# A change to a kernel

A Trainium2 kernel in Tile. Each change is traced through the code before it is run; then its result is given, and at the end why.

## The inputs

From the reference program:

~~~python
D_MODEL = 1024
BATCH = 1
SEQ = 512
DEPTH = 2
CHUNK = 64
Q_BLOCK = 128
EPS = 1e-6
ML_HEADS = 4
ML_HD = 256
ML_W = ML_HEADS * ML_HD
ML_CONV = 4
GLA_HEADS = 4
GLA_DK = 64
GLA_DV = 128
GLA_WK = GLA_HEADS * GLA_DK
GLA_W = GLA_HEADS * GLA_DV
GLA_RANK = 16
GLA_TAU = 16.0
DSA_HEADS = 4
DSA_HD = 128
DSA_W = DSA_HEADS * DSA_HD
IDX_HEADS = 8
IDX_DIM = 64
TOPK_MAX = 256
REL_BUCKETS = 32
REL_MAX_DIST = 128
D_MIX = ML_W + GLA_W + DSA_W
COLUMN_LAYOUT = (
    ('ml_q', ML_W), ('ml_k', ML_W), ('ml_v', ML_W), ('ml_o', ML_W), ('ml_z', ML_W),
    ('ml_i', ML_HEADS), ('ml_f', ML_HEADS),
    ('gla_q', GLA_WK), ('gla_k', GLA_WK), ('gla_v', GLA_W), ('gla_a', GLA_RANK), ('gla_r', GLA_W),
    ('dsa_q', DSA_W), ('dsa_k', DSA_W), ('dsa_v', DSA_W), ('dsa_z', DSA_W),
    ('idx_q', IDX_HEADS * IDX_DIM), ('idx_k', IDX_DIM), ('idx_w', IDX_HEADS),
)
N_IN = sum(width for _, width in COLUMN_LAYOUT)
kernel_name = 'hybrid_mlstm_gla_dsa_block'
def setup_inputs(seed: int = 0) -> dict:
    key = jax.random.key(seed)
    ks = jax.random.split(key, 16)
    f32 = jnp.float32
    def nrm(k, shape, scale):
        return jax.random.normal(k, shape, f32) * scale
    x = nrm(ks[0], (BATCH, SEQ, D_MODEL), 1.0)
    norm_g = 1.0 + nrm(ks[1], (DEPTH, D_MODEL), 0.02)
    w_in = nrm(ks[2], (DEPTH, D_MODEL, N_IN), D_MODEL ** -0.5)
    ml_conv_w = nrm(ks[3], (DEPTH, ML_CONV, 2 * ML_W), ML_CONV ** -0.5)
    ml_conv_b = nrm(ks[4], (DEPTH, 2 * ML_W), 0.02)
    ml_b_i = nrm(ks[5], (DEPTH, ML_HEADS), 0.1)
    ml_b_f = jnp.linspace(3.0, 6.0, ML_HEADS, dtype=f32)[None, :] + nrm(ks[6], (DEPTH, ML_HEADS), 0.1)
    ml_norm_g = 1.0 + nrm(ks[7], (DEPTH, ML_W), 0.02)
    gla_w_a = nrm(ks[8], (DEPTH, GLA_RANK, GLA_WK), GLA_RANK ** -0.5)
    gla_b_a = nrm(ks[9], (DEPTH, GLA_WK), 0.02)
    gla_norm_g = 1.0 + nrm(ks[10], (DEPTH, GLA_W), 0.02)
    dsa_q_g = 1.0 + nrm(ks[11], (DEPTH, DSA_HD), 0.02)
    dsa_k_g = 1.0 + nrm(ks[12], (DEPTH, DSA_HD), 0.02)
    w_out = nrm(ks[13], (DEPTH, D_MIX, D_MODEL), D_MIX ** -0.5)
    rel_bias = nrm(ks[14], (REL_BUCKETS, DSA_HEADS), 0.2)
    return {'x': x, 'norm_g': norm_g, 'w_in': w_in, 'ml_conv_w': ml_conv_w, 'ml_conv_b': ml_conv_b,
            'ml_b_i': ml_b_i, 'ml_b_f': ml_b_f, 'ml_norm_g': ml_norm_g, 'gla_w_a': gla_w_a,
            'gla_b_a': gla_b_a, 'gla_norm_g': gla_norm_g, 'dsa_q_g': dsa_q_g, 'dsa_k_g': dsa_k_g,
            'w_out': w_out, 'rel_bias': rel_bias}
def setup_inputs(seed=0):
    import zlib
    import numpy as np
    out = dict(_drawn_inputs(seed))
    spreads = {}
    factors = {'ml_conv_b': 7.647,
     'ml_b_i': 64.0,
     'ml_norm_g': 4.67,
     'gla_b_a': 8.0,
     'gla_norm_g': 7.009,
     'dsa_q_g': 8.0,
     'dsa_k_g': 8.0,
     'rel_bias': 19.316}
    for name, (base, spread) in spreads.items():
        noise = np.random.default_rng([zlib.crc32(name.encode()), seed]).standard_normal(out[name].shape)
        drawn = base * np.exp(spread * noise) if base else spread * noise
        out[name] = jnp.asarray(drawn.astype(out[name].dtype))
    for name, factor in factors.items():
        out[name] = (out[name] * factor).astype(out[name].dtype)
    return out
~~~

## The kernel

This version passes the check below. Parts that the changes do not touch are left out, as marked.

~~~python
import math
from contextlib import ExitStack
import numpy as np
import concourse.bass as bass
import concourse.tile as tile
from concourse import mybir
from concourse._compat import with_exitstack
F32 = mybir.dt.float32
F32R = mybir.dt.float32r
U8 = mybir.dt.uint8
BF16 = mybir.dt.bfloat16
AF = mybir.ActivationFunctionType
OP = mybir.AluOpType
AX = mybir.AxisListType
PSUM = bass.MemoryType.PSUM
DRAM = bass.MemoryType.DRAM
S = 512
D = 1024
DEPTH = 2
NB = S // 128
KT = D // 128
EPS = 1e-6
N_IN = 9312
BUCKETS = 32
OFF = dict(ml_q=0, ml_k=1024, ml_v=2048, ml_o=3072, ml_z=4096, ml_i=5120, ml_f=5124,
# ... lines 26 to 28 left out
LEVELS = (64, 32, 16, 8, 4, 2, 1)
AHEAD_LEVELS = 3
RELW = 640
NEG_INADM = -3.0e38
NEG_TAKEN = -3.3e38
NEG_CUT = -3.2e38
NEG_MASK = -1.0e30
def shape_constants():
    ident = np.eye(128, dtype=np.float32)
    s = np.arange(128)[:, None]
    l = np.arange(128)[None, :]
    lev = np.zeros((128, len(LEVELS), 128), np.float32)
    for i, h in enumerate(LEVELS):
        lev[:, i, :] = (s // (2 * h) == l // (2 * h)) & (s % (2 * h) < h) & (l % (2 * h) >= h)
    rel = np.arange(RELW) - 512
    n = np.abs(rel)
# ... lines 45 to 50 left out
    onehot = (bucket[None, :] == np.arange(BUCKETS)[:, None]).astype(np.float32)
    return {"c_ident": ident, "c_lev": lev, "c_onehot": onehot}
HALVES = (slice(0, 64), slice(64, 128))
MISC = (("idx_k", 64, 0), ("gla_a", 16, 64), ("ml_i", 4, 96), ("ml_f", 4, 100), ("idx_w", 8, 104))
def group_order():
    order = []
    def cols(name, g=0):
        order.append(("in", OFF[name] + 256 * g))
    def out(q):
        order.append(("out", 512 * q, 0))
        order.append(("out", 512 * q, 512))
    def unit(kind, g):
        if kind == "dsa":
            for n in ("dsa_q", "dsa_k", "dsa_v"):
                cols(n, g)
        else:
            for n in ML_ORDER:
                cols(n, g)
    def steps(plan):
        for step in plan:
            if step[0] == "close":
                for g in range(2):
                    cols(step[1], step[2] + g)
                out(step[3])
            else:
                unit(*step)
    cols("gla_v", 0)
# ... lines 78 to 85 left out
ML_ORDER = ("ml_o", "ml_q", "ml_k", "ml_v")
PLAN = (("ml", 0), ("ml", 1), ("ml", 2), ("close", "ml_z", 0, 0), ("ml", 3), ("close", "gla_r", 0, 2), ("dsa", 0), ("dsa", 1), ("close", "ml_z", 2, 1), ("close", "dsa_z", 0, 3))
def pack_weights(w_in, w_out):
    order = group_order()
    pack = np.zeros((DEPTH, len(order), 128, 2048), w_in.dtype)
    for layer in range(DEPTH):
        for i, spec in enumerate(order):
            dst = pack[layer, i]
            if spec[0] == "in":
                w = w_in[layer, :, spec[1]:spec[1] + 256]
                dst.reshape(128, KT, 256)[:] = w.reshape(KT, 128, 256).transpose(1, 0, 2)
            elif spec[0] == "gqk":
                d = dst.reshape(128, KT, 2, 128)
                for b, name in enumerate(("gla_q", "gla_k")):
                    w = w_in[layer, :, OFF[name] + 128 * spec[1]:OFF[name] + 128 * spec[1] + 128]
                    d[:, :, b, :] = w.reshape(KT, 128, 128).transpose(1, 0, 2)
            elif spec[0] == "out":
                w = w_out[layer, spec[1]:spec[1] + 512, spec[2]:spec[2] + 512]
                dst.reshape(128, 4, 512)[:] = w.reshape(4, 128, 512).transpose(1, 0, 2)
            else:
                d = dst[:, 0:1024].reshape(128, KT, 128)
                for name, n, at in MISC:
                    w = w_in[layer, :, OFF[name]:OFF[name] + n]
                    d[:, :, at:at + n] = w.reshape(KT, 128, n).transpose(1, 0, 2)
                dst[:, 0:1024] = d.reshape(128, 1024)
    return pack
PAR_W = 108
TICK_PE = 1.3
TICK_K, TICK_T = 4, 2
SEMAPHORE = 0.2
BEHIND = {"sel": ("dve",)}
BACKLOG = {None: 5.0, "sel": 2.0}
ALONE = ("gla", "ml", "sel", "scores")
BUFFERS = {"gla": 7, "dsa": 2, "ml": 4, "mlv": 1, "conv": 2, "qk": 2, "y": 2, "scores": 4, "gates": 5}
PRIORITY = {"conv": 0, "y": 0, "norm": 0, "split": 0, "ml": 1, "mlv": 1, "scores": 1, "gla": 2, "dsa": 2, "sel": 3}
# ... lines 121 to 135 left out
def free_size(ap):
    return math.prod(ap.shape[1:])
class Meter:
    def __init__(self, engine, name, clock):
        self.engine, self.name, self.clock = engine, name, clock
    def __getattr__(self, op):
        f = getattr(self.engine, op)
        def call(*args, **kw):
            self.clock.book(self.name, self.cost(op, args, kw))
            return f(*args, **kw)
        return call
    def cost(self, op, args, kw):
        out = args[0]
        if op == "dma_start":
            return None
        if self.name == "pe":
            if op == "transpose":
                return 0.107
            n, one_pass = free_size(out), kw["rhs"].dtype == F32R
            return max(n, 256) / 2400 if one_pass else max(4 * n, 128) / 2400
        n = free_size(args[1]) if op in ("max", "reduce_sum") else free_size(out)
        return {"act": 0.11 + n / 1250, "dve": 0.07 + n / 960, "pool": 0.1 + n / 560}[self.name]
class Clock:
    DMA = 2.5
    def __init__(self):
        self.at = dict(pe=0.0, act=0.0, dve=0.0, pool=0.0)
        self.now = 0.0
    def begin(self):
        self.now = self.at["pe"]
    def book(self, engine, cost):
        at = self.at
        if cost is None:
            self.now = max(self.now, at["pe"] + self.DMA)
            return
        at[engine] = max(at[engine], at["pe"]) + cost
        self.now = max(self.now, at[engine])
class Background:
    def __init__(self, clock, buffers):
        self.clock, self.buffers = clock, buffers
        self.tasks = []
    def add(self, gen, kind=None, ready=0.0):
        task = {"gen": gen, "done": False, "kind": kind, "started": False, "ready": ready}
        self.tasks.append(task)
        return task
    def startable(self, task):
        if task["started"]:
            return True
        active = [t["kind"] for t in self.tasks if t["started"]]
        if task["kind"] in ALONE and task["kind"] in active:
            return False
        return sum(BUFFERS.get(k, 0) for k in active + [task["kind"]]) <= self.buffers
    def start(self, gen, kind):
        task = self.add(gen, kind)
        while not self.startable(task):
            self.stall()
        self.step(task)
        return task
    def step(self, task):
        task["started"] = True
        self.clock.begin()
        after = None
        try:
            after = next(task["gen"])
        except StopIteration:
            task["done"] = True
            self.tasks.remove(task)
        task["ready"] = self.clock.at[after] if after else self.clock.now + SEMAPHORE
    def due(self, task):
        late = BACKLOG.get(task["kind"], BACKLOG[None])
        return max(task["ready"], max(self.clock.at[e] for e in BEHIND.get(task["kind"], ("act", "dve", "pool"))) - late)
    def pick(self):
        for task in sorted(self.tasks, key=lambda t: PRIORITY.get(t["kind"], 1)):
            if self.startable(task) and self.due(task) <= self.clock.at["pe"]:
                return task
    def tick(self):
        end = self.clock.at["pe"] + TICK_PE
        task = self.pick()
        while task and self.clock.at["pe"] < end:
            self.step(task)
            task = self.pick()
    def drain(self, *tasks):
        while not all(t["done"] for t in tasks):
            self.stall()
    def stall(self):
        task = self.pick()
        if task:
            self.step(task)
        else:
            self.clock.at["pe"] = min(self.due(t) for t in self.tasks if self.startable(t))
@with_exitstack
def hybrid_kernel(ctx, tc, a, out, dbg=None):
    bass_nc = tc.nc
    clock = Clock()
    class nc:
        tensor = Meter(bass_nc.tensor, "pe", clock)
        scalar = Meter(bass_nc.scalar, "act", clock)
        vector = Meter(bass_nc.vector, "dve", clock)
        gpsimd = Meter(bass_nc.gpsimd, "pool", clock)
        sync = bass_nc.sync
    def D_(name, ap):
        if dbg and name in dbg:
            nc.gpsimd.dma_start(dbg[name], ap)
    ctx.enter_context(tc.manual_schedule())
    N_T4, N_T2, N_F8, VA_BUFS = 8, 21, 2, 1
    W_BUFS, LOAD = 5, 4.5
    const = ctx.enter_context(tc.tile_pool(name="const", bufs=1))
    par = ctx.enter_context(tc.tile_pool(name="par", bufs=2))
    wp = ctx.enter_context(tc.tile_pool(name="wp", bufs=2))
    wk = ctx.enter_context(tc.tile_pool(name="wk", bufs=2))
    sm = ctx.enter_context(tc.tile_pool(name="sm", bufs=8))
    dram = ctx.enter_context(tc.tile_pool(name="dram", bufs=2, space=DRAM))
    psp = ctx.enter_context(tc.tile_pool(name="psp", bufs=3, space=PSUM))
    psa = ctx.enter_context(tc.tile_pool(name="psa", bufs=5, space=PSUM))
    def pp(name):
        return psp.tile([128, 512], F32, tag="pp", name=name)
    def pa(name):
        return psa.tile([128, 512], F32, tag="pa", name=name)
    def t4(name, n=1024):
        return wk.tile([128, 1024], F32, tag="t4", name=name, bufs=N_T4)[:, 0:n]
    def t2(name, n=512):
        return wk.tile([128, 516], F32, tag="t2", name=name, bufs=N_T2)[:, 0:n]
    def f8(name):
        return wk.tile([128, 2048], F32R, tag="f8", name=name, bufs=N_F8)
    def small(name, n=8, bufs=None):
        return sm.tile([128, n], F32, tag=f"s{n}", name=name, bufs=bufs or {1: 10, 4: 14, 8: 3}[n])
    def blocks(t, b):
        return t.rearrange("p (b c) -> p b c", b=b)
    xr = const.tile([128, NB, D], F32, name="xr")
    def load_x(sb):
        nc.sync.dma_start(xr[:, sb, :], a["x"][0, 128 * sb:128 * sb + 128, :])
    load_x(0)
    ident = const.tile([128, 128], F32, name="ident")
    nc.scalar.dma_start(ident, a["c_ident"])
    mhalf = const.tile([128, 8], F32, name="mhalf")
    nc.vector.memset(mhalf, -0.5)
    warm = const.tile([128, 8], F32, name="warm")
    nc.scalar.activation(warm, mhalf, AF.Exp)
    sel0 = const.tile([128, 128], BF16, name="sel0")
    nc.gpsimd.memset(sel0, 0.0)
    nc.gpsimd.memset(sel0[0:64, 64:128], NEG_MASK)
    selt = [sel0] + [const.tile([128, 128 * (i + 1)], BF16, name=f"sel{i}") for i in range(1, NB)]
    head = const.tile([128, 2], F32, name="head")
    nc.vector.memset(head, 0.0)
    for odd, r in enumerate(HALVES):
        nc.vector.memset(head[r, odd:odd + 1], 1.0)
    xhi = const.tile([128, KT, S], F32R, name="xhi")
    xlo = const.tile([128, KT, S], F32R, name="xlo")
    lev = const.tile([128, len(LEVELS), 128], U8, name="lev")
    def rstd_of(ss, n, dim, rs, scale=1.0):
        nc.gpsimd.tensor_scalar(rs, ss, scale / dim, scale * EPS, op0=OP.mult, op1=OP.add)
        nc.gpsimd.tensor_tensor(rs, rs, mhalf[:, :n], op=OP.pow)
    def high_part(ps, hi, gain=None):
        if gain is None:
            nc.scalar.activation(hi, ps, AF.Copy)
        else:
            for c in range(ps.shape[1]):
                nc.scalar.activation(hi[:, c], ps[:, c], AF.Copy, scale=gain[:, c:c + 1])
    def low_part(ps, hi, lo, gain=None):
        if gain is None:
            nc.vector.tensor_sub(lo, ps, hi.bitcast(F32))
        else:
            for c in range(ps.shape[1]):
                nc.vector.scalar_tensor_tensor(lo[:, c], ps[:, c], gain[:, c:c + 1], hi[:, c].bitcast(F32),
                                               op0=OP.mult, op1=OP.subtract)
    def split_task(pieces):
        for ps, hi, _ in pieces:
            high_part(ps, hi)
        yield
        for ps, hi, lo in pieces:
            low_part(ps, hi, lo)
    order = [(layer, i) + spec for layer in range(DEPTH) for i, spec in enumerate(group_order())]
    halves_of = [1 if spec[2] == "misc" else 2 for spec in order]
    to_load = [(k, half) for k in range(len(order)) for half in range(halves_of[k])]
    loaded, ready, parts, half_done = {}, {}, [], []
    state = {"held": 0, "split": 0, "used": 0, "done": 0}
    def load(limit):
        while to_load and state["held"] < limit:
            state["held"] += 1
            k, half = to_load.pop(0)
            layer, i = order[k][:2]
            raw = wp.tile([128, 1024], F32, tag="w", name=f"raw{k}_{half}", bufs=W_BUFS)
            nc.sync.dma_start(raw, a["w_pack"][layer, i, :, 1024 * half:1024 * half + 1024])
            loaded[k, half] = (raw, clock.at["pe"] + LOAD)
    def split():
        k = state["split"]
        if k == len(order):
            return
        state["split"] += 1
        ready[k] = [], []
        for half in range(halves_of[k]):
            parts.append((k,) + loaded.pop((k, half)))
    def split_part():
        if half_done:
            k, raw, hi = half_done.pop()
            lo = wp.tile([128, 1024], F32R, tag="w", name=f"lo{k}", bufs=W_BUFS)
# ... lines 331 to 336 left out
        if parts and parts[0][2] <= clock.at["pe"]:
            k, raw, _ = parts.pop(0)
            hi = wp.tile([128, 1024], F32R, tag="hi", name=f"hi{k}", bufs=4)
            nc.scalar.activation(hi, raw, AF.Copy)
            half_done.append((k, raw, hi))
    def finish_split(k):
        while any(p[0] <= k for p in parts + half_done):
            if not half_done:
                clock.at["pe"] = max(clock.at["pe"], parts[0][2])
            split_part()
    def take(kind, at=None):
        k = state["used"]
        assert order[k][2] == kind and (at is None or order[k][3] == at), (order[k], kind, at)
        state["used"] += 1
        finish_split(k)
        return ready.pop(k)
    def done_with_group():
        finish_split(state["split"] - 1)
        state["held"] -= halves_of[state["done"]]
        state["done"] += 1
        load(W_BUFS - 1)
        split()
    bg = Background(clock, N_T2 - 1)
    def tick():
        split_part()
        bg.tick()
    def mm3(ps, lh, ll, rh, rl, first, last):
        nc.tensor.matmul(ps, lhsT=lh, rhs=rh, start=first, stop=False)
        nc.tensor.matmul(ps, lhsT=lh, rhs=rl, start=False, stop=False)
        nc.tensor.matmul(ps, lhsT=ll, rhs=rh, start=False, stop=last)
    def proj_t(w, blk, s0=0):
        wh, wl = w
        ps = pp("pt")
        c = slice(128 * blk, 128 * blk + 128)
        for k in range(KT):
            mm3(ps[:, s0:S], wh[k][:, c], wl[k][:, c], xhi[:, k, s0:S], xlo[:, k, s0:S], k == 0, k == KT - 1)
            if k % TICK_T == TICK_T - 1 and k < KT - 1:
                tick()
        return ps
    def proj_n(w, pair):
        ps = pp("pn")
        for j in range(2):
            proj_n_half(ps, w, pair, j)
            if j == 0:
                tick()
        return ps
    def proj_n_half(ps, w, pair, j):
        wh, wl = w
        s = slice(128 * (2 * pair + j), 128 * (2 * pair + j) + 128)
        o = ps[:, 256 * j:256 * j + 256]
        for k in range(KT):
            mm3(o, xhi[:, k, s], xlo[:, k, s], wh[k], wl[k], k == 0, k == KT - 1)
            if k % TICK_K == TICK_K - 1 and k < KT - 1:
                tick()
    def chunks_n(name, g, f):
        w = take("in", OFF[name] + 256 * g)
        for pr in range(2):
            f(pr, proj_n(w, pr))
            if pr:
                done_with_group()
            tick()
    def chunks_two(name, f, before):
        ws = [take("in", OFF[name])]
        for pr in range(2):
            pss = [pp("pn") for _ in range(2)]
            for j in range(2):
                before(2 * pr + j)
                for g in range(2):
                    if g == len(ws):
                        ws.append(take("in", OFF[name] + 256))
                    proj_n_half(pss[g], ws[g], pr, j)
                    if j:
                        f(g, pr, pss[g])
                    if pr and j:
                        done_with_group()
                    tick()
    def chunks_t(w, f, s0=0):
        for b in range(2):
            f(b, proj_t(w, b, s0))
            if b:
                done_with_group()
            tick()
    def keep_n(name, g):
        t = blocks(t4(name), NB)
        def f(pr, ps):
            nc.scalar.activation(t[:, 2 * pr:2 * pr + 2, :], blocks(ps, 2), AF.Copy)
        chunks_n(name, g, f)
        return t
    def log_sigmoid(dst, z, tmp):
        nc.vector.scalar_tensor_tensor(tmp, z, -1.0, z, op0=OP.mult, op1=OP.min)
        yield
        nc.scalar.activation(tmp, tmp, AF.Exp)
        nc.scalar.activation(tmp, tmp, AF.Ln, bias=1.0)
        nc.scalar.activation(warm, mhalf, AF.Exp)
        yield
        nc.vector.scalar_tensor_tensor(dst, z, 0.0, tmp, op0=OP.min, op1=OP.subtract)
    skew = dram.tile([4, 128 * RELW], F32, name="skew", bufs=1)
    def bias_rows(h, n):
        rows = skew[h, 128:128 + 128 * (RELW - 1)].rearrange("(p r) -> p r", r=RELW - 1)
        return rows[:, 512 - n:512]
    def build_bias():
# ... lines 438 to 445 left out
        for c in range(2):
            n = RELW // 2
            ps = pa("psb")
            nc.tensor.matmul(ps[0:4, 0:n], lhsT=rb[:BUCKETS, 0:4], rhs=oh[:BUCKETS, n * c:n * c + n],
                             start=True, stop=True)
            nc.scalar.activation(tb[:, n * c:n * c + n], ps[0:4, 0:n], AF.Copy)
        flat = dram.tile([4, RELW], F32, name="flat", bufs=1)
        nc.gpsimd.dma_start(flat, tb)
        nc.gpsimd.dma_start(skew.rearrange("h (p r) -> h p r", r=RELW),
                            flat[:, None, :].to_broadcast([4, 128, RELW]))
        yield
    def load_levels():
        levf = t4("levf", 128 * len(LEVELS)).rearrange("p (v l) -> p v l", l=128)
        nc.scalar.dma_start(levf, a["c_lev"])
        nc.gpsimd.tensor_copy(lev, levf)
    def norm_in(gain, sb):
        xs = t4("xs")
# ... lines 463 to 466 left out
        yield
        nc.scalar.activation(xs, xr[:, sb, :], AF.Copy, scale=rs)
        yield
        split = []
        for half in range(2):
            ps = pa("psx")
            for j in range(4):
                k = 4 * half + j
                nc.tensor.transpose(ps[:, 128 * j:128 * j + 128], xs[:, 128 * k:128 * k + 128], ident)
            d = (slice(None), slice(4 * half, 4 * half + 4), slice(128 * sb, 128 * sb + 128))
            split.append((blocks(ps, 4), xhi[d], xlo[d], gain[:, 4 * half:4 * half + 4]))
            high_part(split[-1][0], split[-1][1], split[-1][3])
# ... lines 479 to 482 left out
    def load_parameters(layer):
        pv = par.tile([128, PAR_W], F32, name="pv")
        nc.scalar.dma_start(pv, a["par_pack"][layer])
        return pv
    params = []
    def norm_task(layer, sb, ready=0.0):
        return bg.add(norm_in(params[layer][:, 88:96], sb), "norm", ready)
# ... lines 490 to 502 left out
    for layer in range(DEPTH):
        L = {}
# ... lines 505 to 507 left out
        wa = par.tile([80, 256], F32, name="wa")
        nc.scalar.dma_start(wa[64:80], a["gla_w_a"][layer])
        nc.vector.tensor_scalar(gq[:, 0:1], gq[:, 0:1], 128.0 ** -0.5, None, op0=OP.mult)
        def y_part(yt, hn, ps, c0, pr):
# ... lines 512 to 518 left out
            if rs is None:
                nc.vector.tensor_tensor(d, d, blocks(zz, 2), op=OP.mult)
            else:
                n = 4 * 256 // rs.shape[1]
                for j in range(512 // n):
# ... lines 524 to 529 left out
            if not yt:
                yt.extend(blocks(f8(n), 4) for n in ("yhi", "ylo"))
            pt = pa("psy")
            for c in range(2):
                for j in range(2):
                    nc.tensor.transpose(pt[:, 256 * c + 128 * j:256 * c + 128 * j + 128],
                                        v[:, 2 * pr + j, 128 * c:128 * c + 128], ident)
            d = (slice(None), slice(c0, c0 + 2), slice(256 * pr, 256 * pr + 256))
            high_part(blocks(pt, 2), yt[0][d], gain)
            yield
            low_part(blocks(pt, 2), yt[0][d], yt[1][d], gain)
        def y_group(name, hns, g0=0):
            yt, tasks = [], []
            def part(g, pr, ps):
                tasks.append(bg.start(y_part(yt, hns[g], ps, 2 * g, pr), "y"))
            for g in range(2):
                chunks_n(name, g0 + g, lambda pr, ps: part(g, pr, ps))
            return yt, tasks
        def w_out_part(q, yt, tasks, after=None):
            ws = [take("out", 512 * q)]
            def chunk(sb, half):
                bg.drain(*tasks[sb // 2::2])
                yhi, ylo = yt
                s = slice(128 * sb, 128 * sb + 128)
                wh, wl = ws[half]
                ps = pp("pw")
                for k in range(4):
                    mm3(ps, yhi[:, k, s], ylo[:, k, s], wh[k], wl[k], k == 0, k == 3)
                    if k == 1:
                        tick()
                dst = xr[:, sb, 512 * half:512 * half + 512]
                nc.vector.tensor_tensor(dst, ps, dst, op=OP.add)
            if after is None:
                for half in range(2):
# ... lines 564 to 572 left out
            for sb, half in ((0, 0), (1, 0), (0, 1), (1, 1), (2, 0), (2, 1), (3, 0), (3, 1)):
# ... lines 574 to 576 left out
                if after == "store":
                    s = slice(128 * sb, 128 * sb + 128)
                    c = slice(512 * half, 512 * half + 512)
                    nc.sync.dma_start(out[0, s, c], xr[:, sb, c])
                elif half:
                    norms.append(norm_task(layer + 1, sb))
                tick()
        def gates_task(misc):
# ... lines 585 to 593 left out
            nc.vector.tensor_scalar(zf, zf, b_if[:, 1:2], None, op0=OP.add)
            tm = t2("tm")[0:4]
            yield from log_sigmoid(zf, zf, tm)
            bc = t2("bc")[0:4]
            nc.vector.tensor_tensor_scan(bc, zf, zf, 0.0, op0=OP.add, op1=OP.bypass)
            nc.vector.tensor_sub(gates[0:4], li, bc)
            yield
            nc.vector.tensor_tensor_scan(li, gates[0:4], gates[0:4], 0.0, op0=OP.max, op1=OP.bypass)
            nc.vector.tensor_add(tm, bc, li)
            nc.vector.tensor_scalar(li, li, -1.0, None, op0=OP.mult)
            yield
            nc.scalar.activation(gates[32:36], tm, AF.Exp, scale=-1.0)
            negm = dram.tile([4, S], F32, name="negm")
            nc.sync.dma_start(negm, li)
            L["negm"] = negm
            yield
            gn = sm.tile([128, NB, 64], F32, tag="gn", name="gn", bufs=1)
            ps = pa("psg")
            for i in range(NB):
                nc.tensor.transpose(ps[:, 64 * i:64 * i + 64], gates[:, 128 * i:128 * i + 128], ident[0:64, 0:64])
            nc.scalar.activation(gn, blocks(ps[:, 0:256], NB), AF.Copy)
            L["gn"] = gn
            D_("gates", gates)
            yield
        def index_weights(misc):
            yield
            iw = small("iw", 32, bufs=1)
            ps = pa("psw")
            for i in range(NB):
                nc.tensor.transpose(ps[:, 128 * i:128 * i + 128], misc[:, 128 * i:128 * i + 128], ident)
            nc.vector.tensor_scalar(blocks(iw, NB), blocks(ps, NB)[:, :, 104:112], 8.0 ** -0.5, None, op0=OP.mult)
            L["iw"] = iw
            yield
        accs = {}
        def scores(i, iqs, ikh, ikl):
            n = 128 * (i + 1)
            iw = L["iw"]
            acc = wk.tile([128, n], F32, tag=f"acc{i}", name=f"acc{i}", bufs=1)
            def add(h, rel):
                sc = iw[:, 8 * i + h:8 * i + h + 1]
                if h == 0:
                    nc.vector.tensor_scalar(acc, rel, sc, None, op0=OP.mult)
                else:
                    nc.vector.scalar_tensor_tensor(acc, rel, sc, acc, op0=OP.mult, op1=OP.add)
            pend = []
            for h in range(8):
                r = HALVES[h % 2]
                ps = pa("pss")
                q = iqs[h // 4][:, h % 4, 128 * (i - 1):128 * i]
                nc.tensor.matmul(ps[:, 0:n], lhsT=q, rhs=ikh[:, 0:n], start=True, stop=False)
                nc.tensor.matmul(ps[:, 0:n], lhsT=q[r], rhs=ikl[r, 0:n], start=False, stop=True)
                rel = t2("relu", n)
                nc.scalar.activation(rel, ps[:, 0:n], AF.Relu, scale=0.125)
                for p in pend:
                    add(*p)
                pend = [(h, rel)]
                yield "act"
            for p in pend:
                add(*p)
            D_(f"score{i}", acc)
            nc.gpsimd.memset(acc[0:64, n - 64:n], NEG_INADM)
            accs[i] = acc
            yield
        def select(i):
            while i not in accs:
                yield
            acc = accs[i]
            n = 128 * (i + 1)
            for r in range(16):
                m8 = small("m8", 8)
                nc.vector.max(m8, acc)
                nc.vector.match_replace(acc, m8, acc, NEG_TAKEN)
                if r % 2:
                    yield
            nc.vector.tensor_scalar(selt[i], acc, NEG_CUT, NEG_MASK, op0=OP.is_gt, op1=OP.mult)
        def qk_part(dst, ps, which, pr):
            qn = t2("qn")
            rs = small("rq", 4)
            for c in range(4):
                nc.scalar.activation(blocks(qn, 4)[:, c], blocks(ps, 4)[:, c], AF.Square, accum_out=rs[:, c:c + 1])
            nc.scalar.activation(qn, ps, AF.Copy)
            yield
            rstd_of(rs, 4, 128, rs)
            yield
            for c in range(4):
                nc.scalar.activation(blocks(qn, 4)[:, c], blocks(qn, 4)[:, c], AF.Copy, scale=rs[:, c:c + 1])
            yield
            pt = pa("psq")
            for j in range(2):
                for hh in range(2):
                    nc.tensor.transpose(pt[:, 256 * hh + 128 * j:256 * hh + 128 * j + 128],
                                        qn[:, 256 * j + 128 * hh:256 * j + 128 * hh + 128], ident)
            nc.scalar.activation(dst[:, :, 256 * pr:256 * pr + 256], blocks(pt, 2), AF.Copy,
                                 scale=gq[:, which:which + 1])
            yield
        def gla_products(lhs, rhs, cross=False):
            pss = [pa("psga"), pa("psgb")]
            for blk in range(NB):
                for seg in range(1 if cross else 2):
                    cs = slice(128 * blk + 64 * seg, 128 * blk + 64 * seg + 64)
                    cl = slice(128 * blk + 64, 128 * blk + 128) if cross else cs
                    for odd, r in enumerate(HALVES):
                        nc.tensor.matmul(pss[odd][64 * seg:64 * seg + 64, 64 * blk:64 * blk + 64],
                                         lhsT=lhs[r, cs], rhs=rhs[r, cl], start=True, stop=True)
            return [blocks(p[:, 0:256], NB) for p in pss]
        def gla_task(p, misc, q, k, gv, hns):
            za = t2("za")
            ps = pa("psz")
            nc.tensor.matmul(ps, lhsT=wa[64:80, 128 * p:128 * p + 128], rhs=misc[64:80, :], start=True, stop=True)
            nc.scalar.activation(za, ps, AF.Identity, bias=b_a[:, p:p + 1])
            yield
            ta = t2("ta")
            yield from log_sigmoid(za, za, ta)
            cum = ta
            for i in range(NB):
                c = slice(128 * i, 128 * i + 128)
                nc.vector.tensor_tensor_scan(cum[:, c], za[:, c], za[:, c], 0.0, op0=OP.add, op1=OP.bypass)
            yield
            decs, cooked = [], []
            def halves(t, hs):
                return t.rearrange("p (n t h) -> p n t h", t=2, h=hs)
            def differences(hs):
                dec = t2("dec")
                v, cv = halves(dec, hs), halves(cum, hs)
                ref = cv[:, :, 0, hs - 1:hs].to_broadcast([128, S // (2 * hs), hs])
                nc.gpsimd.tensor_tensor(v[:, :, 0, :], ref, cv[:, :, 0, :], op=OP.subtract)
                nc.gpsimd.tensor_tensor(v[:, :, 1, :], cv[:, :, 1, :], ref, op=OP.subtract)
                decs.append((dec, hs))
            def decays():
                dec, hs = decs.pop(0)
                nc.scalar.activation(dec, dec, AF.Exp, scale=1.0 / 16.0)
                cooked.append((dec, hs))
            def weigh():
                dec, hs = cooked[-1]
                v, kv, qv = (halves(t, hs) for t in (dec, k, q))
                nc.vector.tensor_tensor(v[:, :, 0, :], v[:, :, 0, :], kv[:, :, 0, :], op=OP.mult)
                nc.vector.tensor_tensor(v[:, :, 1, :], v[:, :, 1, :], qv[:, :, 1, :], op=OP.mult)
            kd = za
            c4 = blocks(cum, NB)
            el = small("el", NB)
            nc.scalar.activation(el, c4[:, :, 127], AF.Exp, scale=1.0 / 16.0)
            nc.gpsimd.tensor_tensor(blocks(kd, NB), c4[:, :, 127:128].to_broadcast([128, NB, 128]), c4, op=OP.subtract)
            differences(LEVELS[0])
            yield
            nc.scalar.activation(kd, kd, AF.Exp, scale=1.0 / 16.0)
            decays()
            differences(LEVELS[1])
            yield
            nc.vector.tensor_mul(kd, kd, k)
            qk = t2("qk")
            nc.vector.tensor_mul(qk, q, k)
            weigh()
            yield
            pt = pa("pskd")
            m = NB - 1
            for blk in range(m):
                nc.tensor.transpose(pt[:, 128 * blk:128 * blk + 128], kd[:, 128 * blk:128 * blk + 128], ident)
            kdn = t2("kdn", 128 * m)
            nc.scalar.activation(kdn, pt[:, 0:128 * m], AF.Copy)
            st = blocks(t4("st", 256 * m), m)
            nc.gpsimd.memset(st[0:64, :, 128:256], 0.0)
            nc.gpsimd.memset(st[64:128, :, 0:128], 0.0)
            yield
            pss = [blocks(pa("psst"), 2) for _ in range(2)]
            for blk in range(m):
                nc.tensor.matmul(pss[blk // 2][:, blk % 2], lhsT=kdn[:, 128 * blk:128 * blk + 128], rhs=gv[:, blk, :],
                                 start=True, stop=True)
            for blk in range(m):
                pv = pss[blk // 2][:, blk % 2]
                for hh, r in enumerate(HALVES):
                    c = slice(128 * hh, 128 * hh + 128)
                    if blk == 0:
                        nc.vector.tensor_copy(st[r, 0, c], pv[r, c])
                    else:
                        nc.vector.scalar_tensor_tensor(st[r, blk, c], st[r, blk - 1, c], el[r, blk:blk + 1], pv[r, c],
                                                       op0=OP.mult, op1=OP.add)
            att = [blocks(t2("att"), NB) for _ in range(2)]
            for odd in range(2):
                nc.gpsimd.memset(att[odd][64:128, :, 0:64], 0.0)
            yield
            ps = pa("psd")
            for blk in range(NB):
                nc.tensor.matmul(ps[:, 2 * blk:2 * blk + 2], lhsT=qk[:, 128 * blk:128 * blk + 128], rhs=head,
                                 start=True, stop=True)
            pv = blocks(ps[:, 0:2 * NB], NB)
            for odd in range(2):
                for r in HALVES:
                    nc.vector.tensor_tensor(att[odd][r, :, r], pv[r, :, odd:odd + 1].to_broadcast([64, NB, 64]),
                                            ident[r, None, r].to_broadcast([64, NB, 64]), op=OP.mult)
            yield
            for i, hs in enumerate(LEVELS):
                if i + 2 < len(LEVELS):
                    differences(LEVELS[i + 2])
                cur = cooked.pop(0)[0]
                cross = hs == 64
                for odd, pv in enumerate(gla_products(cur, cur, cross)):
                    if cross:
                        nc.scalar.activation(att[odd][0:64, :, 64:128], pv[0:64], AF.Copy)
                    else:
                        for r in HALVES:
                            nc.vector.copy_predicated(att[odd][r, :, r],
                                                      lev[r, i, None, r].to_broadcast([64, NB, 64]), pv[r])
                if decs:
                    decays()
                    yield
                    weigh()
                yield
            eb = cum
            nc.scalar.activation(eb, cum, AF.Exp, scale=1.0 / 16.0)
            yield
            nc.vector.tensor_mul(eb, eb, q)
            bg.buffers += 2
            yield
            rs = sm.tile([128, 2 * NB], F32, tag=f"rg{p}", name="rg", bufs=1)
            for bp in range(2):
                o = pa("pog")
                for j in range(2):
                    blk = 2 * bp + j
                    oj = o[:, 256 * j:256 * j + 256]
                    if blk:
                        nc.tensor.matmul(oj, lhsT=eb[:, 128 * blk:128 * blk + 128], rhs=st[:, blk - 1, :],
                                         start=True, stop=False)
                    for hh in range(2):
                        nc.tensor.matmul(oj[:, 128 * hh:128 * hh + 128], lhsT=att[hh][:, blk, :],
                                         rhs=gv[:, blk, 128 * hh:128 * hh + 128],
                                         start=blk == 0, stop=blk == 0 or hh == 1)
                d = gv[:, 2 * bp:2 * bp + 2, :]
                for c in range(4):
                    at = slice(128 * (c % 2), 128 * (c % 2) + 128)
                    nc.scalar.activation(d[:, c // 2, at], blocks(o, 4)[:, c], AF.Square,
                                         accum_out=rs[:, 4 * bp + c:4 * bp + c + 1])
                nc.scalar.activation(d, blocks(o, 2), AF.Copy)
                yield
            rstd_of(rs, 8, 128, rs, 4.0)
            hns[p] = (gv, rs, pv_[:, 104 + 2 * p:106 + 2 * p])
        def dsa_task(g, i, hh, ready, q, k, v, prev):
            while not ready():
                yield
            n = 128 * (i + 1)
            bs = t2("bs", n)
            nc.sync.dma_start(bs, bias_rows(2 * g + hh, n))
            yield
            yield
            nc.gpsimd.tensor_tensor(bs, bs, selt[i], op=OP.add)
            yield
            ps = pa("psl")
            nc.tensor.matmul(ps[:, 0:n], lhsT=q[:, hh, 128 * i:128 * i + 128], rhs=k[:, hh, 0:n],
                             start=True, stop=True)
            st4 = small("dst", 4)
            mx1, nm, rsum, rinv = (st4[:, c:c + 1] for c in range(4))
            nc.vector.tensor_tensor_reduce(bs, ps[:, 0:n], bs, 1.0, -3.0e38, op0=OP.add, op1=OP.max, accum_out=mx1)
            nc.vector.tensor_scalar(nm, mx1, -1.0, None, op0=OP.mult)
            yield
            nc.scalar.activation(bs, bs, AF.Exp, bias=nm, accum_out=rsum)
            yield
            pt = pa("pst")
            for j in range(i + 1):
                nc.tensor.transpose(pt[:, 128 * j:128 * j + 128], bs[:, 128 * j:128 * j + 128], ident)
            pT = t2("pT", n)
            nc.scalar.activation(pT, pt[:, 0:n], AF.Copy)
            nc.vector.tensor_scalar(rinv, rsum, 2.0, None, op0=OP.mult)
            nc.vector.reciprocal(rinv, rinv)
            yield
            while prev and not prev[-1]["done"]:
                yield
            o = pa("pod")[:, 0:128]
            for j in range(i + 1):
                nc.tensor.matmul(o, lhsT=pT[:, 128 * j:128 * j + 128], rhs=v[:, j, 128 * hh:128 * hh + 128],
                                 start=j == 0, stop=j == i)
            nc.vector.tensor_scalar(v[:, i, 128 * hh:128 * hh + 128], o, rinv, None, op0=OP.mult)
            yield
        def conv(dst, ps, b, ch):
            buf = t2("cbuf", 516)
            nc.gpsimd.memset(buf[:, 0:3], 0.0)
            nc.scalar.activation(buf[:, 3:515], ps, AF.Copy)
            acc = t2("cacc")
            nc.scalar.activation(acc, ps, AF.Identity, scale=cw[:, 3, ch:ch + 1], bias=cb[:, ch:ch + 1])
            yield
            for j in (2, 1, 0):
                nc.vector.scalar_tensor_tensor(acc, buf[:, j:j + 512], cw[:, j, ch:ch + 1], acc,
                                               op0=OP.mult, op1=OP.add)
            yield
            th = buf[:, 0:512]
            nc.scalar.activation(th, acc, AF.Tanh, scale=0.5)
            yield
            nc.vector.scalar_tensor_tensor(acc, th, 1.0, acc, op0=OP.add, op1=OP.mult)
            yield
            hi, lo = (t[:, b, :] for t in dst)
            high_part(acc, hi)
            yield
            low_part(acc, hi, lo)
        def ml_products(h, qT, kT, convs, got, before):
            gn = L["gn"]
            nm = t2("negm")
            nc.sync.dma_start(nm, L["negm"][h:h + 1, :].to_broadcast([128, S]))
            swp = []
            yield
            yield
            def weights(j):
                sw = t2("sw", S - 128 * j)
                nc.scalar.activation(sw, nm[:, 128 * j:S], AF.Exp, bias=gn[:, j, h:h + 1])
                return sw
            def causal(sw):
                nc.gpsimd.affine_select(sw[:, 0:128], sw[:, 0:128], pattern=[[1, 128]], compare_op=OP.is_ge,
                                        fill=0.0, base=0, channel_multiplier=-1)
# ... lines 899 to 905 left out
            for j in range(NB):
                n = S - 128 * j
                sw = nxt
                ps = pa("psS")
                for b in range(2):
                    c, e = slice(128 * j, 128 * j + 128), slice(128 * j, S)
                    mm3(ps[:, 0:n], kT[0][:, b, c], kT[1][:, b, c], qT[0][:, b, e], qT[1][:, b, e], b == 0, b == 1)
                nc.vector.scalar_tensor_tensor(sw, ps[:, 0:n], 1.0 / 64.0, sw, op0=OP.mult, op1=OP.mult)
# ... lines 914 to 918 left out
                hi, lo = (wk.tile([128, n], F32R, tag=f"sw{x}{j}", name=f"sw{x}{j}", bufs=1) for x in "hl")
# ... lines 920 to 929 left out
        def ml_values(h, got, hms):
# ... lines 931 to 937 left out
            ss = sm.tile([128, NB], F32, tag=f"rm{h}", name="rm", bufs=1)
            def square(i):
                junk = t2("mjunk", 256)
                nc.scalar.activation(junk, hm[:, i, :], AF.Square, accum_out=ss[:, i:i + 1])
            for i in range(NB):
                o = pa("pom")
                for j in range(i + 1):
                    c = slice(128 * (i - j), 128 * (i - j) + 128)
                    mm3(o[:, 0:258], swp[j][0][:, c], swp[j][1][:, c], va[0][:, j, :], va[1][:, j, :],
                        j == 0, j == i)
# ... lines 948 to 961 left out
        def keep_gv(g, pr, ps):
            nc.scalar.activation(gv[g][:, 2 * pr:2 * pr + 2, :], blocks(ps, 2), AF.Copy)
        chunks_two("gla_v", keep_gv, lambda sb: bg.drain(norms[sb]))
        norms.clear()
# ... lines 966 to 968 left out
        ps = proj_t(w, 0)
        misc = t2("misc")
        nc.scalar.activation(misc, ps, AF.Copy)
        idx = [f8(n) for n in ("idx0", "idx1")]
        iqs = [blocks(t[:, 0:1536], 4) for t in idx]
        ikh, ikl = (t[:, 1536:2048] for t in idx)
        low, high = HALVES
        t_idx = [bg.start(split_task([(ps[low], ikh[r], ikl[r]) for r in (low, high)]), "split")]
        D_("misc", misc)
# ... lines 978 to 981 left out
        def split_queries(g):
            def f(b, ps):
                t_idx.append(bg.start(query_task(iqs[g][:, 2 * b:2 * b + 2, :], ps[:, 128:512]), "split"))
            return f
        def query_task(d, ps):
            for odd, r in enumerate((low, high)):
                high_part(ps[r], d[r, odd, :])
            yield
            for odd, (r, o) in enumerate(((low, high), (high, low))):
                nc.vector.tensor_sub(d[o, odd, :], ps[r], d[r, odd, :].bitcast(F32))
        for g in range(2):
            chunks_t(take("in", OFF["idx_q"] + 256 * g), split_queries(g), 128)
# ... lines 994 to 998 left out
        def gla_unit(p):
            bg.buffers -= 2
            q, k = t2("gq"), t2("gk")
            def keep(b, ps):
                nc.scalar.activation((q, k)[b], ps, AF.Copy, scale=(0.125, 1.0)[b])
            chunks_t(take("gqk", p), keep)
            done["gla", p] = [bg.add(gla_task(p, misc, q, k, gv[p], hn_g), "gla")]
        def dsa_unit(g):
            t_qk = []
            qk = []
            for which, name in enumerate(("dsa_q", "dsa_k")):
                dst = blocks(t4("dqk"), 2)
                qk.append(dst)
                def part(pr, ps):
                    t_qk.append(bg.start(qk_part(dst, ps, which, pr), "qk"))
                chunks_n(name, g, part)
            v = keep_n("dsa_v", g)
# ... lines 1016 to 1019 left out
                    def ready(i=i):
                        return all(t["done"] for t in t_qk + [t_bias]) and (i == 0 or t_sel[i]["done"])
# ... lines 1022 to 1024 left out
        def waiting(h=None):
            return not all("products" in st for n, st in states.items() if n != h)
        def products_done(h):
            while waiting(h):
                bg.stall()
        def ml_unit(h):
            so = blocks(t4("so"), NB)
            got, dst, convs, va, t_va = {}, {}, [], [], []
            states[h] = got
            def gate(pr, ps):
                d = so[:, 2 * pr:2 * pr + 2, :]
                nc.scalar.activation(d, blocks(ps, 2), AF.Tanh, scale=0.5)
                nc.gpsimd.tensor_scalar(d, d, 0.5, 0.5, op0=OP.mult, op1=OP.add)
            def values(pr, ps):
                if not va:
                    if h:
                        bg.drain(*done["ml", h - 1])
                    va.extend(wk.tile([128, NB, 258], F32R, tag=n, name=n, bufs=VA_BUFS) for n in ("vah", "val"))
                    for t, v in zip(va, (1.0, 0.0)):
                        nc.gpsimd.memset(t[:, :, 256:258].bitcast(F32), v)
                d = (slice(None), slice(2 * pr, 2 * pr + 2), slice(0, 256))
                t_va.append(bg.start(split_task([(blocks(ps, 2), va[0][d], va[1][d])]), "split"))
            for name in ML_ORDER:
                if name == "ml_o":
                    chunks_n(name, h, gate)
                elif name == "ml_v":
                    chunks_n(name, h, values)
                    got["values"] = (so, va, t_va)
                else:
                    which = int(name == "ml_k")
                    def part(b, ps):
                        if which not in dst:
                            if not which:
                                bg.drain(t_gates, *t_scores)
                                products_done(h)
                            t = f8(name)
                            dst[which] = [blocks(t[:, 0:1024], 2), blocks(t[:, 1024:2048], 2)]
                        convs.append(bg.start(conv(dst[which], ps, b, 8 * which + 2 * h + b), "conv"))
                    chunks_t(take("in", OFF[name] + 256 * h), part)
                    if which:
                        done["ml", h] = [bg.add(ml_values(h, got, hn_m), "mlv")]
                        before = done["ml", h - 1] if h else []
                        bg.add(ml_products(h, dst[0], dst[1], convs, got, before), "ml")
        if layer == 0:
            t_bias = bg.add(build_bias())
        for p in range(2):
            gla_unit(p)
        for n, step in enumerate(PLAN):
            if step[0] != "close":
                {"dsa": dsa_unit, "ml": ml_unit}[step[0]](step[1])
# ... lines 1075 to 1079 left out
            yt, tasks = y_group(name, [hn[g0], hn[g0 + 1]], g0)
            w_out_part(quarter, yt, tasks, None if not last else "norm" if layer + 1 < DEPTH else "store")
_INS = ["x", "gla_w_a", "rel_bias"]
def host_arrays(inputs):
    arrays = {name: np.ascontiguousarray(inputs[name]) for name in _INS}
    arrays["w_pack"] = pack_weights(np.asarray(inputs["w_in"]), np.asarray(inputs["w_out"]))
    arrays["par_pack"] = pack_parameters({k: np.asarray(v) for k, v in inputs.items()})
    arrays.update(shape_constants())
    return arrays
def kernel(**inputs):
    import concourse.bacc as bacc
    from concourse.bass_utils import run_bass_kernel_spmd
    nc = bacc.Bacc("TRN2", target_bir_lowering=False, num_devices=1)
    arrays = host_arrays(inputs)
    aps = {}
    for name, v in arrays.items():
        aps[name] = nc.dram_tensor(name, v.shape, mybir.dt.from_np(v.dtype), kind="ExternalInput").ap()
    out = nc.dram_tensor("out_0_dram", (1, S, D), F32, kind="ExternalOutput").ap()
# ... lines 1098 to 1102 left out
~~~

## The check

Each version is built for the chip and then run in the instruction-level simulator with its race detector on. The run must end, and the outputs must be finite and agree with the reference within bounds. A version can fail by a data race, a semaphore race, a deadlock, NaN or inf, wrong values, a read of memory that it has not written, or a refusal by the build. The simulator fills memory that was never written with NaN and refuses most reads of bytes that still belong to an earlier tile. Tile gives a tile its slot at its first write; tiles of one tag take their slots in the order in which the code first writes them, while other ready work may be reordered; a deadlock over slots is found when the kernel is built.

## Change 1, to the kernel above

~~~diff
--- before.py
+++ after.py
@@ -686,16 +686,15 @@
             nc.scalar.activation(dst[:, :, 256 * pr:256 * pr + 256], blocks(pt, 2), AF.Copy,
                                  scale=gq[:, which:which + 1])
             yield
-        def gla_products(lhs, rhs, cross=False):
-            pss = [pa("psga"), pa("psgb")]
+        def gla_products(cur, hs):
+            ps = pa("psga").rearrange("p (o b n h) -> p o b n h", o=2, b=NB, h=hs)
             for blk in range(NB):
-                for seg in range(1 if cross else 2):
-                    cs = slice(128 * blk + 64 * seg, 128 * blk + 64 * seg + 64)
-                    cl = slice(128 * blk + 64, 128 * blk + 128) if cross else cs
-                    for odd, r in enumerate(HALVES):
-                        nc.tensor.matmul(pss[odd][64 * seg:64 * seg + 64, 64 * blk:64 * blk + 64],
-                                         lhsT=lhs[r, cs], rhs=rhs[r, cl], start=True, stop=True)
-            return [blocks(p[:, 0:256], NB) for p in pss]
+                c = slice(128 * blk, 128 * blk + 128)
+                for odd, r in enumerate(HALVES):
+                    nc.tensor.matmul(ps[:, odd, blk], lhsT=cur[r, c],
+                                     rhs=cur[r, c].rearrange("p (n t h) -> p n t h", t=2, h=hs)[:, :, 1, :],
+                                     start=True, stop=True)
+            return ps
         def gla_task(p, misc, q, k, gv, hns):
             za = t2("za")
             ps = pa("psz")
@@ -785,14 +784,14 @@
                 if i + 2 < len(LEVELS):
                     differences(LEVELS[i + 2])
                 cur = cooked.pop(0)[0]
-                cross = hs == 64
-                for odd, pv in enumerate(gla_products(cur, cur, cross)):
-                    if cross:
-                        nc.scalar.activation(att[odd][0:64, :, 64:128], pv[0:64], AF.Copy)
+                ps = gla_products(cur, hs)
+                for odd in range(2):
+                    dst = att[odd].rearrange("p b (n t h) -> p b n t h", t=2, h=hs)[:, :, :, 1, :]
+                    if hs == 64:
+                        nc.scalar.activation(dst[0:64, :, 0], ps[0:64, odd, :, 0], AF.Copy)
                     else:
-                        for r in HALVES:
-                            nc.vector.copy_predicated(att[odd][r, :, r],
-                                                      lev[r, i, None, r].to_broadcast([64, NB, 64]), pv[r])
+                        mask = lev[:, i].rearrange("p (n t h) -> p n t h", t=2, h=hs)[:, None, :, 1, :]
+                        nc.vector.copy_predicated(dst, mask.to_broadcast([128, NB, 64 // hs, hs]), ps[:, odd])
                 if decs:
                     decays()
                     yield
~~~

### Trace

1. The diff, hunk by hunk.
   - `gla_products(lhs, rhs, cross)` becomes `gla_products(cur, hs)`. The two tag-"pa" tiles `psga` and `psgb` become the single tile `psga`, viewed as `p (o b n h)`. The `seg` loop goes. Each matmul now writes `ps[:, odd, blk]` from `lhsT=cur[r, c]` and a strided `rhs`.
   - In `gla_task`, the level loop takes one `ps`. `dst` becomes a strided view of `att[odd]`. The hs=64 copy is re-indexed, and the two `copy_predicated` calls per half become one over 128 partitions with a mask cut from `lev[:, i]`.

2. Shapes of the new PSUM view. The tile is `[128, 512]` F32, 2 KiB per partition, so exactly one bank. With o=2, b=4 and h=hs, n is 512/(8·hs) = 64/hs.
   - At hs=64, n=1; at hs=8, n=8; at hs=1, n=64.
   - `ps[:, odd, blk]` always holds 64 columns, starting at 256·odd + 64·blk. The first trip (blk 0, odd 0) covers 0..63, its partner (blk 0, odd 1) covers 256..319, a middle trip (blk 2, odd 0) covers 128..191, and the last (blk 3, odd 1) covers 448..511.
   - The eight outputs tile the bank with no overlap, so every column is written before the vector or scalar engine reads it.

3. Operands. `cur[r, c]` is 64 partitions by 128 columns, so the output has 128 partitions. The moving operand `[:, :, 1, :]` is `[64, n, hs]`, 64 elements, matching the output's free shape. Both are F32 as before. `cur` comes from `cooked`, filled by `decays()` and weighed by `weigh()` before use, so no new name is unwritten. These operands are legal.

4. Are the values right? In `cur`, t=0 columns hold weighted keys and t=1 columns weighted queries. The product now pairs all 128 columns s with the 64 query columns l.
   - `lev[:, i]` is 1 only where s and l share a 2h block, s is in the lower half and l in the upper. Every 1 has l at t=1, so cutting the mask to t=1 loses nothing.
   - For hs ≤ 32 the mask is zero across the 64-blocks, so the full-height copy leaves `att[odd][0:64, :, 64:128]` and the zeroed `att[odd][64:128, :, 0:64]` alone.
   - At hs=64, `dst[0:64, :, 0]` is `[64, 4, 64]` at columns 64..127, and `ps[0:64, odd, :, 0]` is `[64, 4, 64]`. They match.
   The arithmetic is sound if the products land intact.

5. Does the predicated copy touch unwritten bytes? All four quadrants of `att[odd]` are set beforehand: the gpsimd memset, the two diagonal products, and the hs=64 copy, which is level 0. The mask broadcasts over b with step 0, giving `[128, 4, 64/hs, hs]`, the shape of `dst` and `ps[:, odd]`. `dst` steps b by 128 and n by 2·hs elements, with dim 0 keeping the partitions. All operands start at partition 0, so the quadrants agree. That place closes.

6. Slots. Each call now takes one "pa" slot out of five instead of two, and the tile is read by both `odd` copies before the next level's call. Demand falls; nothing here forms a new cycle.

7. Accumulation bits. Every matmul has `start=True, stop=True` and covers its own columns once. The Trainium skill's PSUM page says that a first matmul clears only `has_written` bits over the bank and the quadrants, not data. Columns already written therefore keep their values, and nobody accumulates onto them. No fault from the flags.

8. Which part of the PE array does each matmul use? `r` is `HALVES[odd]`: partitions 0..63 for odd 0 and 64..127 for odd 1. The operands therefore start at row 0 and row 64, giving a contraction of 64 on two different row tiles. In issue order, the trips are:
   - (blk 0, odd 0): rows 0..63, bank of `psga`, columns 0..63, output partitions 0..127.
   - (blk 0, odd 1): rows 64..127, same bank, columns 256..319, output partitions 0..127.
   - (blk 1, odd 0): rows 0..63, same bank, columns 64..127; and so on to (blk 3, odd 1).
   Row tiles alternate on each of the eight matmuls, all into one bank and all four quadrants.

9. Does something keep such neighbours apart? The Trainium skill's PSUM page states that different row tiles cannot access the same bank at the same time, that the ISA does not restrict it, and that two such writes into one bank × quadrant raise the collision even at 4 or more fp32 columns per matmul. Here there are 64. The TensorE page adds that matmuls on different row groups run concurrently, starting about 4 ns apart, although they start and end in program order.
   - Disjoint columns do not help, since the conflict is by bank and quadrant.
   - Between the two matmuls the printed code has only the loop step: no engine change, no read by another engine, no tick. Both run on the tensor queue, and Tile adds only queue order between two TensorE instructions, which is not enough across row tiles.

10. What did the removed lines provide? `pss = [pa("psga"), pa("psgb")]` with `pss[odd]` gave each row tile its own bank: rows 0..63 always wrote `psga` and rows 64..127 always `psgb`. The former `seg` split changed only the output partitions, hence column tiles, which may share a bank. The diff removes that separation.

11. Might the case be like `scores`, which puts a full-height matmul and a `q[r]` matmul into one bank? There the first uses all 128 rows, so it overlaps the rows of the second and the pair is not on disjoint row tiles. In `gla_products` the rows are disjoint on each neighbour pair, so that comparison gives no cover.

12. Weighing. Shapes, masks, initialised bytes and slots hold. The one fault is the shared bank for the two row halves, present at the first level, in the first `gla_task` of layer 0, on every schedule, and again at all seven levels. The forecast is that the race detector reports a PSUM bank conflict between two tensor-engine writes before any value comparison is reached.

Verdict before the run: it fails with a data race (chance of passing: 6 in 100).

### Result

The version failed with a data race.

~~~text
PsumBankConflict: PSUM bank conflict (core 0): PE WRITE(psga_1251) and the earlier PE WRITE(psga_1251) both use PSUM bank 6, partitions 0-31, and nothing orders them: the earlier instruction is PE instruction #630 and engine PE is only synchronized with PE instructions through #609. PSUM collision: two Tensor Engine matmuls from different row tiles (stationary operands at SBUF partitions 0 and 64, tiling mode 64x128) write the same PSUM bank quadrant (partitions 0-127 and 0-127) without ordering. The PE array runs different row tiles of one tiling mode concurrently; on trn2 this is NRT error 1004 (PSUM_COLLISION) at 4 or more fp32 columns per matmul and silently wrong sums at 1-2 columns.
Prior Instruction I-1252 :  PE Matmult wait:S[Activation_49]>=117 out=[dt.float32@psga_1251_set:[[512, 128], [1, 64]]] in=[dt.float32@dec_976_set+64:[[516, 64], [1, 64]], dt.float32@dec_976_set:[[516, 64], [1, 128]]] start_tensor_calc=True stop_tensor_calc=True tile_size=(64, 128) tile_position=(0, 0) 
Current Instruction I-1253 :  PE Matmult out=[dt.float32@psga_1251_set+256:[[512, 128], [1, 64]]] in=[dt.float32@dec_976_set+33088:[[516, 64], [1, 64]], dt.float32@dec_976_set+33024:[[516, 64], [1, 128]]] start_tensor_calc=True stop_tensor_calc=True tile_size=(64, 128) tile_position=(64, 0) 
~~~

## Trying a fix

Step 9 found this fault and step 10 the lost separation. In the message, I-1252 at tile_position (0, 0) and I-1253 at (64, 0) both write psga_1251 in bank 6, at offsets 0 and 256. The repair gives each row half its own bank.

~~~diff
--- before.py
+++ after.py
@@ -688,9 +688,9 @@
             yield
         def gla_products(cur, hs):
-            ps = pa("psga").rearrange("p (o b n h) -> p o b n h", o=2, b=NB, h=hs)
+            ps = [t[:, 0:256].rearrange("p (b n h) -> p b n h", b=NB, h=hs) for t in (pa("psga"), pa("psgb"))]
             for blk in range(NB):
                 c = slice(128 * blk, 128 * blk + 128)
                 for odd, r in enumerate(HALVES):
-                    nc.tensor.matmul(ps[:, odd, blk], lhsT=cur[r, c],
+                    nc.tensor.matmul(ps[odd][:, blk], lhsT=cur[r, c],
                                      rhs=cur[r, c].rearrange("p (n t h) -> p n t h", t=2, h=hs)[:, :, 1, :],
                                      start=True, stop=True)
@@ -789,8 +789,8 @@
                     dst = att[odd].rearrange("p b (n t h) -> p b n t h", t=2, h=hs)[:, :, :, 1, :]
                     if hs == 64:
-                        nc.scalar.activation(dst[0:64, :, 0], ps[0:64, odd, :, 0], AF.Copy)
+                        nc.scalar.activation(dst[0:64, :, 0], ps[odd][0:64, :, 0], AF.Copy)
                     else:
                         mask = lev[:, i].rearrange("p (n t h) -> p n t h", t=2, h=hs)[:, None, :, 1, :]
-                        nc.vector.copy_predicated(dst, mask.to_broadcast([128, NB, 64 // hs, hs]), ps[:, odd])
+                        nc.vector.copy_predicated(dst, mask.to_broadcast([128, NB, 64 // hs, hs]), ps[odd])
                 if decs:
                     decays()
~~~

Rows 0 to 63 now write only psga and rows 64 to 127 only psgb, and two live tiles never share a bank. Each call takes two of the five "pa" slots, as the passing kernel did, and both are read before the next level. The four matmuls of a tile fill columns 0 to 255. What remains is the strided view and the broadcast mask, whose values no run has yet checked; their shapes match by count. Chance of passing: 88 in 100.

The patched version passed the check.

The pass confirms the strided products and the widened `copy_predicated` on separate banks; the patched version was not run on a chip. The patch cures the fault: concurrent row tiles no longer share a bank, and no wait was added between them. It gives up the merged tile, so a call again takes two "pa" slots. The printed code shows no other place that needs the same mend.

## Why change 1 failed

The Trainium skill's PSUM page gives the deciding rule: different row tiles may not access one PSUM bank at the same time, and software must order them. Before the change, `pss[odd]` in `gla_products` protected these lines by giving each row half a bank of its own.

A chip would be harmed: the PSUM page measures error 1004 at 4 or more fp32 columns for such writes, and here there are 64.

The trace in hindsight. The forecast of the failure was right. Step 8 decided it by listing the row halves against the single bank; steps 9 and 10 tied this to queue order and to the removed `psgb`. Step 7's accumulation-bit reasoning holds. The patched version keeps the strided operands, the widened `copy_predicated` and the t=1 mask, and its pass settles for the simulator the doubts closed in steps 3 to 5. Step 6's count of one "pa" slot per call fits the failing version; the patched version returns to two.

Step 1's "the two `copy_predicated` calls per half become one" is right where a half means one value of `odd`: the old code made two calls per `odd`, one for each entry of `HALVES`, and the new code makes one. Step 10 is false in "changed only the output partitions": `seg` also chose the operand columns, through `cs` and `cl`; its conclusion that each row tile had its own bank is unaffected.

To carry over. When a change puts matmuls from different row tiles of one tiling mode into one PSUM bank and quadrant, as by merging their PSUM tiles, check that each row tile still has its own bank or that something beyond tensor-queue order keeps their writes from running at the same time; disjoint columns do not separate them.
